# A change to a kernel

A Trainium2 kernel in raw Bass. Each change is traced through the code before it is run; then its result is given, and at the end why.

## The inputs

From the reference program:

~~~python
D_MODEL = 1024
BATCH = 1
SEQ = 512
DEPTH = 1
D_MIX = 2 * D_MODEL
SSD_INNER = D_MIX // 2
SSD_HEAD_DIM = 64
SSD_HEADS = SSD_INNER // SSD_HEAD_DIM
SSD_GROUPS = 2
SSD_HEADS_PER_GROUP = SSD_HEADS // SSD_GROUPS
SSD_STATE = 128
CONV_WIDTH = 4
CONV_DIM = SSD_INNER + 2 * SSD_GROUPS * SSD_STATE
CHUNK = 128
POOL_WINDOWS = (2, 4, 8, 16)
POOL_WIDTH = D_MIX - SSD_INNER
POOL_GROUP_DIM = POOL_WIDTH // len(POOL_WINDOWS)
IN_PROJ_DIM = SSD_INNER + CONV_DIM + SSD_HEADS + POOL_WIDTH
MEM_LEN = 256
XATTN_HEADS = 4
XATTN_HEAD_DIM = D_MODEL // XATTN_HEADS
D_FF = int(math.ceil((8 * D_MODEL / 3) / 256) * 256)
EPS = 1e-6
DEPTH_2 = 2
N_A_LAYERS = DEPTH_2 // 2
N_B_LAYERS = DEPTH_2 - N_A_LAYERS
HEAD_DIM = 64
SB_HEADS = D_MODEL // HEAD_DIM
NSA_HEADS = D_MODEL // HEAD_DIM
NSA_KV_GROUPS = 4
NSA_HPG = NSA_HEADS // NSA_KV_GROUPS
CMP_LEN = 32
CMP_STRIDE = 16
CMP_HIDDEN = 256
SEL_LEN = 64
SEL_TOPK = 16
WINDOW = 512
D_FF_2 = 4 * D_MODEL
ROPE_THETA = 500000.0
def setup_inputs(seed=0):
    out = dict(first_inputs(seed))
    for name, value in second_inputs(seed + 1).items():
        if name != "x":
            out[name + "_2"] = value
    return out
def setup_inputs(seed=0):
    import zlib
    import numpy as np
    out = dict(_drawn_inputs(seed))
    spreads = {}
    factors = {'conv_b': 2.851,
     'd_skip': 6.62,
     'ssd_norm': 4.462,
     'pool_scale': 4.826,
     'xattn_norm': 8.0,
     'mem_norm': 8.0,
     'ffn_norm': 4.197,
     'kv_norm_2': 8.0,
     'cmp_pos_2': 2.78,
     'nsa_gate_b_2': 7.194,
     'final_norm_2': 2.87}
    for name, (base, spread) in spreads.items():
        noise = np.random.default_rng([zlib.crc32(name.encode()), seed]).standard_normal(out[name].shape)
        drawn = base * np.exp(spread * noise) if base else spread * noise
        out[name] = __import__('jax').numpy.asarray(drawn.astype(out[name].dtype))
    for name, factor in factors.items():
        out[name] = (out[name] * factor).astype(out[name].dtype)
    return out
~~~

## The kernel

This version passes the check below. Parts that the changes do not touch are left out, as marked.

~~~python
import concourse.bass as bass
from concourse import mybir
import numpy as np
F = mybir.dt.float32
I32 = mybir.dt.int32
R = mybir.dt.float32r
BF = mybir.dt.bfloat16
ALU = mybir.AluOpType
ACT = mybir.ActivationFunctionType
AX = mybir.AxisListType
S, D, ML = 512, 1024, 256
NEG = -1.0e30
# ... lines 13 to 32 left out
        at, w = CONST[name]
# ... lines 34 to 46 left out
        at = CONST["CNT"][0] + 16 * n
# ... lines 48 to 51 left out
        at = CONST["NEGM"][0] + 32 * b
# ... lines 53 to 69 left out
class Mark:
    def __init__(self, lane, sem, by=1):
        self.lane, self.sem, self.by, self.n, self.values, self.final = lane, sem, by, 0, {}, False
    def up(self, *key):
        self.n += self.by
        self.lane.last = (self.sem, self.n)
        if key:
            assert not self.final or self.values[key] == self.n, (self.sem.name, key)
            assert self.final or key not in self.values, (self.sem.name, key)
            self.values[key] = self.n
        return self.sem, self.by
    def name(self, *key):
        self.values[key] = self.n
    def at(self, *key):
        if not self.final:
            return self.sem, self.by
        return self.sem, self.values[key]
    def now(self):
        return self.sem, self.n
class Skipped:
    def then_inc(self, sem, by):
        return None
# ... lines 92 to 96 left out
    def wait_ge(self, sem, value):
        if self.seen.get(sem.name, 0) < value:
            self.seen[sem.name] = value
            if self.e is not None:
                self.e.wait_ge(sem, value)
# ... lines 102 to 121 left out
        self.copy = e.copy if e else self.skip
# ... lines 123 to 133 left out
class Buf:
    def __init__(self, t, *freed):
        self.t, self.freed = t, list(freed)
class Ring:
    def __init__(self, bufs):
        self.bufs, self.i = bufs, 0
    def next(self):
        b = self.bufs[self.i % len(self.bufs)]
        self.i += 1
        return b
class Pair:
    def __init__(self, hi, lo):
        self.hi, self.lo = hi, lo
def program(nc, A, cols_d, const_d, out_d):
    NR, NH = 5, 4
# ... lines 149 to 155 left out
    def sb(name, shape, dt=F):
        t = nc.alloc_sbuf_tensor_at(name, shape, dt, offset=base[0])
        base[0] += size(shape, dt)
        assert base[0] <= limit, (name, base[0], limit)
        return t
    class Phase:
        def __init__(self, at, tag):
            self.at, self.tag = at, tag
        def sb(self, name, shape, dt=F):
            t = nc.alloc_sbuf_tensor_at(f"{self.tag}_{name}", shape, dt, offset=self.at)
            self.at += size(shape, dt)
            assert self.at <= limit, (name, self.at, limit)
            return t
    cols = sb("cols", [128, NCOLS])
    cst = sb("cst", [128, CONST["TRI"][0]])
    maskb = sb("maskb", [128, 4, 128], BF)
    Ib = sb("Ib", [128, 128], BF)
# ... lines 173 to 176 left out
    WH = [sb(f"wh{i}", [128, 1024], R) for i in range(NH)]
    WL = [sb(f"wl{i}", [128, 1024], R) for i in range(NH)]
    XAT = base[0]
    X = Pair(sb("XH", [128, 8, S], R), sb("XL", [128, 8, S], R))
# ... lines 181 to 184 left out
    tmp = Ring([Buf(sb(f"tmp{i}", [128, S])) for i in range(4)])
# ... lines 186 to 189 left out
    PS = [Buf(nc.alloc_psum_tensor(f"ps{i}", [128, 512], F)) for i in range(8)]
    psr = Ring(PS[0:7])
    NB = PS[7]
# ... lines 193 to 203 left out
    w_hi, w_lo = mark(a_, "weights_hi"), mark(v_, "weights_lo")
    x_hi, x_lo = mark(a_, "x_hi"), mark(v_, "x_lo")
    h_new, v_made = mark(v_, "h_new"), mark(v_, "dve_made")
    a_made, g_made = mark(a_, "act_made"), mark(g_, "pool_made")
    act_squared = mark(a_, "act_squared")
    proj, turned = mark(pe_, "projected"), mark(pe_, "turned")
    summed, scored, mixed = mark(pe_, "summed"), mark(pe_, "scored"), mark(pe_, "mixed")
    def col(name, k, n=1, p=128):
        at, _ = COLS[name]
        return cols[0:p, at + k:at + k + n]
    def con(name, p0=0, p1=128, a=0, b=None):
        at, w = CONST[name]
        return cst[p0:p1, at + a:at + (w if b is None else b)]
    use = {}
    def plan(buf, ev, *freed):
        assert ev not in use, ev
        use[ev] = (buf.t, buf.freed)
        buf.freed = list(freed)
    def take(e, ev):
        t, freed = use[ev]
        for m, key in freed:
            e.wait_ge(*m.at(*key))
        return t
    def got(ev):
        return use[ev][0]
# ... lines 229 to 232 left out
    RW, RI, U, UI, plain_units = [], {}, [], {}, set()
# ... lines 234 to 239 left out
        UI[name] = len(U)
        U.append((kind, r, shape))
        return UI[name]
    def unit(name, ap, plain=False):
# ... lines 244 to 252 left out
        before = pairs_of.get("last")
# ... lines 254 to 366 left out
    def shaped(t, i):
        k, n = U[i][2]
        return t[:, 0:k * n].rearrange("p (k n) -> p k n", k=k)
# ... lines 370 to 390 left out
    def act_weights(e, upto):
        for i in range(nexts["hi"], min(upto + 1, len(U))):
            nexts["hi"] = i + 1
            if i in plain_units:
                continue
            wait_source(e, i)
            if i >= NH:
                e.wait_ge(*proj.at("unit", i - NH))
            e.copy(shaped(WH[i % NH], i), source(i)).then_inc(*w_hi.up(i))
    def dve_weights(e, upto):
        for i in range(nexts["lo"], min(upto + 1, len(U))):
            nexts["lo"] = i + 1
            if i in plain_units:
                continue
            wait_source(e, i)
            e.wait_ge(*w_hi.at(i))
            e.tensor_tensor(shaped(WL[i % NH], i), source(i), shaped(WH[i % NH], i).bitcast(F),
                            ALU.subtract).then_inc(*w_lo.up(i))
    def pool_sums(e, name, turned):
        a, b, q0, before = pairs_of[name]
# ... lines 411 to 429 left out
    def mm(e, out, a, b, start, stop):
        return e.matmul(out, a, b, start=start, stop=stop, skip_group_check=True)
    def project(e, name, x, tag, out, key, nk=8, c=0, k0=0, n=S, m=128):
        i = UI[name]
        e.wait_ge(*w_lo.at(i))
        wh, wl = shaped(WH[i % NH], i), shaped(WL[i % NH], i)
        for k in range(nk):
            e.wait_ge(*x_lo.at(tag, k0 + k))
# ... lines 438 to 444 left out
    def act_hi(e, x, tag, k, src, scale=None, n=S):
        if scale is None:
            e.copy(x.hi[:, k, 0:n], src).then_inc(*x_hi.up(tag, k))
# ... lines 448 to 450 left out
        hi, lo = x.hi[:, k, 0:n], x.lo[:, k, 0:n]
# ... lines 452 to 471 left out
    def plan_square(n, k):
        if k == 0:
            plan(acc, ("acc", n), (summed, (n,)))
        else:
            plan(sqr.next(), ("sq", n, k), (summed, (n,)) if lone(n, k) else (g_made, ("acc", n, k)))
# ... lines 477 to 488 left out
    def act_square(e, n, k, src):
        e.activation(square_of(e, n, k)[:, :], src, ACT.Square).then_inc(*act_squared.up(n, k))
    def pool_add(e, n, k, squared):
        if k and not lone(n, k):
            a = got(("acc", n))
            e.wait_ge(*squared.at(n, 0))
            e.wait_ge(*squared.at(n, k))
            if k > 1:
                e.wait_ge(*g_made.at("acc", n, k - 1))
            e.tensor_tensor(a[:, :], a[:, :], got(("sq", n, k))[:, :], ALU.add).then_inc(*g_made.up("acc", n, k))
    def pe_sum(e, n):
# ... lines 500 to 503 left out
        if n == "end":
            e.wait_ge(*act_squared.at(n, 7))
# ... lines 506 to 522 left out
    def dve_diag(e, n):
        d = take(e, ("diag", n))
        e.wait_ge(*v_made.at("inv", n))
        e.tensor_tensor(d[:, :].rearrange("p (i c) -> p i c", i=4), con("I").unsqueeze(1).to_broadcast([128, 4, 128]),
                        inv(n).unsqueeze(2).to_broadcast([128, 4, 128]), ALU.mult).then_inc(*v_made.up("diag", n))
    def pe_spread(e, n):
# ... lines 529 to 532 left out
        f.then_inc(*mixed.up("spread", n))
    def act_rs(e, n, readers):
        e.wait_ge(*mixed.at("spread", n))
        for m, key in readers:
            e.wait_ge(*m.at(*key))
        e.copy(rs[:, :], got(("spread", n))[:, :]).then_inc(*a_made.up("rs", n))
# ... lines 539 to 541 left out
    def add_h(e, ver, was, o, src):
        e.wait_ge(*h_new.at(was, o))
        e.tensor_tensor(H[:, o, :], H[:, o, :], src, ALU.add).then_inc(*h_new.up(ver, o))
    xt = Phase(PH0, "p0").sb("xt", [128, 4, D])
    xv = A["x"][0].rearrange("(i p) d -> p i d", p=128)
    p0 = Phase(PH0 + 49152, "p0")
# ... lines 548 to 551 left out
        at = CONST[name][0] - CONST["TRI"][0]
# ... lines 553 to 560 left out
    def act_keep(e, k):
        e.wait_ge(*x_lo.at("mix", k))
        e.copy(H[:, k, :], got(("x", k))[:, :]).then_inc(*a_made.up("hx", k))
# ... lines 564 to 595 left out
    def pe_start_piece(e, k):
        i = UI["v0"]
        t = got(("mix", 0)) if k else take(e, ("mix", 0))
        e.wait_ge(*w_lo.at(i))
        e.wait_ge(*x_lo.at("mix", k))
        wh, wl = shaped(WH[i % NH], i), shaped(WL[i % NH], i)
# ... lines 602 to 604 left out
        if k == 7:
            f.then_inc(*proj.up("mix", 0))
# ... lines 607 to 624 left out
    def dve_start(e):
        e.memset(maskb[:, :, :], 0.0).then_inc(*v_made.up("awake"))
# ... lines 627 to 642 left out
        e.tensor_copy(Ib[:, :], con("I"))
# ... lines 644 to 649 left out
    ph = Phase(PH0, "mx")
# ... lines 651 to 654 left out
    xc = ph1.sb("xc", [128, 4, D])
    bc = ph.sb("bc", [128, 4, S])
    btok = ph.sb("btok", [128, 4, 2, 128])
    cb = ph.sb("cb", [128, 2, S])
    r2 = ph.at
    yp = Pair(ph.sb("yh", [128, 4, S], R), ph.sb("yl", [128, 4, S], R))
    prev = Phase(r2, "mz").sb("prev", [128, 3, D])
    zt = ph.sb("z", [128, 8, S])
    pads = Ring([Buf(ph.sb(f"pad{i}", [128, 528])) for i in range(2)])
    dtt = ph.sb("dtt", [128, 10, 64])
    early = Phase(PH0 + 4 * 8 * S * 4, "mv")
# ... lines 666 to 674 stand in the diff
    JM += [("op", 0, o, m) for o in range(4) for m in range(2)]
    JM += [("pool", g, m) for g in (2, 3) for m in range(2)]
    JM += [("xbc", 0), ("xbc", 1)]
    JM += [("op", 1, o, m) for o in range(4) for m in range(2)]
    JM += [("xbc", k) for k in range(2, 8)]
    JM += [("z", k) for k in range(8)]
    NM = len(JM) - 5
    LAG = 4
    NZ = {k: NM - 3 + k for k in range(8)}
    NOP = {half: max(n for n, j in enumerate(JM) if j[:2] == ("op", half)) for half in range(2)}
    NPOOL = max(n for n, j in enumerate(JM) if j[0] == "pool")
    def mix_unit(n):
        kind, *a = JM[n]
        return kind + "".join(str(i) for i in (a[:2] if kind == "op" else a[:1]))
    def plan_mix_evict(n):
        kind, *a = JM[n]
        if kind == "dt":
            plan(tmp.next(), ("dts",), (turned, ("dt",)))
        elif kind == "v":
            plan(pads5.next(), ("pad", n), (v_made, ("pooled", a[0])))
            plan(sums.next(), ("vsum", a[0]), (v_made, ("pooled", a[0])))
        elif kind == "xbc":
            ring = pads5 if a[0] >= 8 else pads
            plan(ring.next(), ("pad", n), (v_made, ("conv", a[0])))
            plan(tmp.next(), ("co", n), (a_made, ("conv", a[0])))
        elif kind == "z" and a[0] < 6:
            plan(sqr.next(), ("zt", n), (a_made, ("z", a[0])))
    def plan_mix_late(n):
# ... lines 703 to 707 left out
        elif kind == "xbc":
            k = a[0]
            freed = (v_made, ("xc", k)) if k < 8 else (v_made, ("btok", k - 8)) if k < 10 else (a_made, ("cb", k - 10))
            plan(psr.next(), ("turn", n), freed)
    def mix_bank_freed(n):
        kind, *a = JM[n]
        if kind == "pool":
            return x_lo, (f"yp{a[0] // 2}", 2 * (a[0] % 2) + a[1])
        if kind == "op":
            return h_new, (f"p{a[0]}", 2 * a[1] + a[2])
        return v_made, ("scaled", n)
    NCG = [(c, g) for g in range(2) for c in range(3)]
    def evicted_at(n):
# ... lines 721 to 726 stand in the diff
            if n == 0:
                plan(tmp.next(), ("dtw",), (proj, ("mix", JM.index(("dt",)))))
            if n == 2:
                plan_spread("n1")
            for b in evicted_at(n):
                plan_mix_evict(b)
            for b in late_at(n):
                plan_mix_late(b)
            if n == 23:
                plan(NB, ("dtsum",), (a_made, ("ed",)), (v_made, ("adiff",)))
            if n == 29:
                plan(NB, ("cpT",), (a_made, ("cp",)))
        plan_mix_evict(NM - 1)
        for n in range(NM - LAG, NM):
            plan_mix_late(n)
        for cg in NCG[0:3]:
            plan(tmp.next(), ("xd", *cg), (mixed, ("state", *cg)))
        plan(psr.next(), ("mix", NM), mix_bank_freed(NM))
        for n, cg in enumerate(NCG):
            plan(psr.next(), ("state", *cg), (v_made, ("prev", *cg)))
            if n + 3 < 6:
                plan(tmp.next(), ("xd", *NCG[n + 3]), (mixed, ("state", *NCG[n + 3])))
            if n % 2 and n < 5:
                j = NM + 1 + n // 2
# ... lines 751 to 777 stand in the diff
        kind, *a = JM[n]
        t = take(e, ("mix", n))
        name, key = mix_unit(n), ("mix", n)
        if kind == "pool":
            g, m = a
            project(e, name, dp, "dp", t[:, :], key, nk=2, c=128 * m, k0=2 * g)
        elif kind == "op":
            half, o, m = a
            project(e, name, yp, f"yp{half}", t[:, :], key, nk=4, c=128 * m)
        elif kind == "dt":
            w = step_weights()
            e.wait_ge(*v_made.at("dtw"))
            for k in range(8):
                e.wait_ge(*h_x(k)[0].at(*h_x(k)[1]))
            for k in range(8):
                r = 32 * (k % 4)
                f = mm(e, t[r:r + 32, :], w[:, k, :], H[:, k, :], k < 4, k >= 4)
            f.then_inc(*proj.up(*key))
            if not proj.final:
                proj.name("unit", UI["dt"])
        else:
            project(e, name, X, "mix", t[:, :], key)
# ... lines 800 to 807 left out
    def pe_mix_late(e, n):
# ... lines 809 to 816 left out
        elif kind == "xbc":
            k = a[0]
            t = take(e, ("turn", n))
            e.wait_ge(*a_made.at("conv", k))
            if k >= 10:
                g = k - 10
                for c in range(4):
                    f = mm(e, t[:, 128 * c:128 * c + 128], bc[:, g, 128 * c:128 * c + 128],
                           bc[:, 2 + g, 128 * c:128 * c + 128], True, True)
                f.then_inc(*scored.up("cb", g))
            else:
                src = bc[:, k - 8, :] if k >= 8 else xsf[:, k, :]
                f = turns(e, t, [(128 * c, 128, src[:, 128 * c:128 * c + 128], con("I")) for c in range(4)])
                f.then_inc(*turned.up("xbc", k))
    def tcol(i, p=128):
# ... lines 832 to 863 stand in the diff
                pe_mix_job(e, n)
            if n == 2:
                e.wait_ge(*cst_in.at(0))
                pe_spread(e, "n1")
            for b in late_at(n):
                pe_mix_late(e, b)
            if n == 23:
                t = take(e, ("dtsum",))
                e.wait_ge(*v_made.at("dt"))
                mm(e, t[:, 0:64], con("TU"), tcol(1), True, True).then_inc(*scored.up("acs"))
            if n == 25:
                t = got(("dtsum",))
                e.wait_ge(*v_made.at("acs"))
                mm(e, t[:, 64:128], con("LAST"), tcol(2), True, True).then_inc(*scored.up("last"))
            if n == 29:
# ... lines 879 to 885 stand in the diff
        pe_mix_job(e, NM)
        for n, (c, g) in enumerate(NCG):
            t = take(e, ("state", c, g))
            e.wait_ge(*g_made.at("xd", c, g))
            e.wait_ge(*v_made.at("btok", g))
# ... lines 891 to 905 stand in the diff
        e.wait_ge(*v_made.at("dt4"))
        e.activation(tcol(5), tcol(4), ACT.Abs).then_inc(*a_made.up("abs"))
        e.wait_ge(*a_made.at("abs"))
        e.activation(tcol(5), tcol(5), ACT.Exp, scale=-1.0).then_inc(*a_made.up("eabs"))
        e.activation(tcol(8)[:, 0:16], col("a_log", 0, 16), ACT.Exp).then_inc(*a_made.up("alog"))
    def act_mix_late(e, n):
# ... lines 912 to 916 left out
        elif kind == "xbc" and a[0] >= 10:
            g = a[0] - 10
            e.wait_ge(*scored.at("cb", g))
            e.copy(cb[:, g, :], got(("turn", n))[:, :]).then_inc(*a_made.up("cb", g))
    def act_mix_tap(e, n):
        kind, *a = JM[n]
        if kind == "xbc":
            k = a[0]
            if k == 0:
                e.wait_ge(*proj.at("mix", NPOOL))
# ... lines 927 to 929 left out
    def act_mix_evict(e, n):
        kind, *a = JM[n]
        if kind == "xbc":
            k = a[0]
            o = got(("co", n))
            e.wait_ge(*v_made.at("conv", k))
            dst = bc[:, k - 8, :] if k >= 8 else xsf[:, k, :]
            e.activation(dst, o[:, :], ACT.Silu, bias=col("conv_b", k)).then_inc(*a_made.up("conv", k))
        elif kind == "pool":
            k = 2 * a[0] + a[1]
            e.wait_ge(*proj.at("mix", n))
            if k >= 4:
                e.wait_ge(*proj.at("mix", NOP[0]))
# ... lines 943 to 949 left out
    def act_mix(e):
        for n in range(NM):
# ... lines 952 to 967 left out
                act_step(e)
            if n == 26:
                e.wait_ge(*scored.at("last"))
                e.activation(tcol(9), got(("dtsum",))[:, 64:128], ACT.Exp).then_inc(*a_made.up("ed"))
                e.wait_ge(*v_made.at("adiff"))
# ... lines 973 to 979 stand in the diff
        act_mix_evict(e, NM)
# ... lines 981 to 1004 stand in the diff
    def act_y(e, j):
        e.wait_ge(*v_made.at("y", j))
        if j == 0:
            e.wait_ge(*proj.at("mix", NZ[7]))
        act_hi(e, X, "y", j, xsf[:, j, :], col("ssd_norm", j))
        act_square(e, "y", j, xsf[:, j, :])
    def dve_mix_evict(e, n):
        kind, *a = JM[n]
        if kind == "pool":
            return
        bank = got(("mix", n))
        e.wait_ge(*proj.at("mix", n))
        if kind == "dt":
            t = take(e, ("dts",))
            scaled(e, "n1", t[:, :], bank).then_inc(*v_made.up("scaled", n))
        elif kind in ("v", "xbc"):
            t = take(e, ("pad", n))
            scaled(e, "n1", t[:, 16:528], bank).then_inc(*v_made.up("scaled", n))
        elif kind == "op":
            half, o, m = a
            o = 2 * o + m
            if half == 0:
                e.wait_ge(*h_x(o)[0].at(*h_x(o)[1]))
                e.tensor_tensor(H[:, o, :], H[:, o, :], bank[:, :], ALU.add).then_inc(*h_new.up("p0", o))
            else:
                add_h(e, "p1", "p0", o, bank[:, :])
        elif a[0] < 6:
            t = take(e, ("zt", n))
            scaled(e, "n1", t[:, :], bank).then_inc(*v_made.up("scaled", n))
        else:
            e.wait_ge(*g_made.at("vsum", 7))
            e.wait_ge(*v_made.at("pooled", 7))
            e.wait_ge(*v_made.at("conv", 11))
            e.wait_ge(*a_made.at("conv", 11))
            scaled(e, "n1", zt[:, a[0], :], bank).then_inc(*v_made.up("scaled", n))
    def dve_mix_conv(e, n):
        kind, *a = JM[n]
        if kind == "xbc":
# ... lines 1043 to 1046 left out
            for j in range(1, 4):
                f = e.scalar_tensor_tensor(o[:, :], t[:, 13 + j:525 + j], col("conv_w", 12 * j + k), o[:, :],
                                           ALU.mult, ALU.add)
                if j < 3:
                    f.then_inc(*v_made.up())
                    e.wait_ge(*v_made.now())
            f.then_inc(*v_made.up("conv", k))
        elif kind == "pool":
            k = 2 * a[0] + a[1]
            e.wait_ge(*proj.at("mix", n))
            dve_lo(e, yp, f"yp{k // 4}", k % 4, got(("mix", n))[:, :], col("pool_scale", k))
    def dve_step(e, part):
        if part == 0:
            e.wait_ge(*turned.at("dt"))
            bias = col("dt_bias", 0, 16).unsqueeze(1).to_broadcast([128, 4, 16])
            e.tensor_tensor(tv(4), got(("dtT",))[:, 0:64].rearrange("p (c h) -> p c h", c=4), bias,
                            ALU.add).then_inc(*v_made.up("dt4"))
        elif part == 1:
            e.wait_ge(*v_made.at("dt4"))
            e.wait_ge(*a_made.at("eabs"))
            e.tensor_scalar(tcol(6), tcol(5), 2.0, None, ALU.add).then_inc(*v_made.up())
            e.wait_ge(*v_made.now())
            e.reciprocal(tcol(6), tcol(6)).then_inc(*v_made.up())
            e.wait_ge(*v_made.now())
            e.tensor_tensor(tcol(5), tcol(5), tcol(6), ALU.mult).then_inc(*v_made.up())
            e.wait_ge(*v_made.now())
            e.tensor_tensor(tcol(6), tcol(5), tcol(5), ALU.mult).then_inc(*v_made.up())
            e.wait_ge(*v_made.now())
            e.tensor_scalar(tcol(7), tcol(6), 2.0 / 15, 2.0 / 13, ALU.mult, ALU.add).then_inc(*v_made.up("poly"))
        else:
            e.wait_ge(*v_made.at("poly"))
            for m in (11, 9, 7) if part == 2 else (5, 3, 1):
                e.tensor_tensor(tcol(7), tcol(7), tcol(6), ALU.mult).then_inc(*v_made.up())
                e.wait_ge(*v_made.now())
                e.tensor_scalar(tcol(7), tcol(7), 2.0 / m, None, ALU.add).then_inc(*v_made.up())
                e.wait_ge(*v_made.now())
            if part == 3:
                e.tensor_tensor(tcol(7), tcol(7), tcol(5), ALU.mult).then_inc(*v_made.up())
                e.wait_ge(*v_made.now())
                e.scalar_tensor_tensor(tcol(0), tcol(4), 0.0, tcol(7), ALU.max, ALU.add).then_inc(*v_made.up())
                e.wait_ge(*v_made.now())
                e.wait_ge(*a_made.at("alog"))
                av = dtt[:, 8, 0:16].unsqueeze(1).to_broadcast([128, 4, 16])
                e.scalar_tensor_tensor(tv(1), tv(0), -1.0, av, ALU.mult, ALU.mult).then_inc(*v_made.up("dt"))
    def dve_mix_late(e, n):
        kind, *a = JM[n]
        if kind == "v":
# ... lines 1094 to 1099 left out
            e.wait_ge(*v_made.now())
# ... lines 1101 to 1105 left out
        elif kind == "xbc":
            k = a[0]
            t = got(("turn", n))
            if k < 8:
                e.wait_ge(*turned.at("xbc", k))
                e.wait_ge(*v_made.at("dt"))
                e.wait_ge(*proj.at("mix", NPOOL))
# ... lines 1113 to 1115 left out
                e.tensor_tensor(dst, src, dd.unsqueeze(3).to_broadcast([128, 4, 2, 64]),
                                ALU.mult).then_inc(*v_made.up("xc", k))
# ... lines 1118 to 1122 left out
    def dve_state(e, c, g):
# ... lines 1124 to 1126 left out
        e.wait_ge(*mixed.at("state", c, g))
        e.wait_ge(*a_made.at("ed"))
        if c == 0:
            e.wait_ge(*proj.at("mix", NOP[1]))
            e.tensor_copy(dst, bt[:, :]).then_inc(*v_made.up("prev", c, g))
        else:
            e.wait_ge(*v_made.at("prev", c - 1, g))
            e.tensor_tensor(dst.rearrange("p (h d) -> p h d", h=8),
                            prev[:, c - 1, 512 * g:512 * g + 512].rearrange("p (h d) -> p h d", h=8),
                            edc[:, c, 8 * g:8 * g + 8].unsqueeze(2).to_broadcast([128, 8, 64]),
                            ALU.mult).then_inc(*v_made.up())
            e.wait_ge(*v_made.now())
            e.tensor_tensor(dst, dst, bt[:, :], ALU.add).then_inc(*v_made.up("prev", c, g))
    def dve_sum_parts(e):
        e.wait_ge(*v_made.at("acs"))
        e.tensor_copy(cpt[:, :, 0:16], tv(2)).then_inc(*v_made.up())
        for n in range(2):
# ... lines 1144 to 1151 stand in the diff
        e.wait_ge(*a_made.at("seg", h))
        e.wait_ge(*a_made.at("cb", g))
        e.tensor_tensor(sg[:, :], got(("hs", h))[:, :], cb[:, g, :], ALU.mult).then_inc(*v_made.up("segcb", h))
    def dve_head_y(e, j):
        e.wait_ge(*mixed.at("y", 2 * j + 1))
        e.wait_ge(*a_made.at("conv", j))
        y = got(("yb", j))
        e.scalar_tensor_tensor(y[:, :], xsf[:, j, :], col("d_skip", j), y[:, :], ALU.mult,
                               ALU.add).then_inc(*v_made.up("yd", j))
        e.wait_ge(*v_made.at("yd", j))
        e.wait_ge(*a_made.at("z", j))
        e.tensor_tensor(xsf[:, j, :], y[:, :], zt[:, j, :], ALU.mult).then_inc(*v_made.up("y", j))
    def dve_y(e, j):
        e.wait_ge(*v_made.at("y", j))
        dve_lo(e, X, "y", j, xsf[:, j, :], col("ssd_norm", j))
    def dve_mix(e):
        for b in pads5.bufs:
# ... lines 1169 to 1179 stand in the diff
            e.tensor_tensor(dsel[:, :], dsel[:, :], con("I", a=a, b=a + 16), ALU.add).then_inc(*v_made.up())
        for n in range(NM):
            if n > 2:
                dve_mix_evict(e, n - 1 if n > 3 else 0)
            dve_weights(e, UI[mix_unit(n)] + 2)
# ... lines 1185 to 1198 left out
            if n == 24:
                t = got(("dtsum",))
                e.wait_ge(*scored.at("acs"))
                e.tensor_copy(tcol(2), t[:, 0:64]).then_inc(*v_made.up("acs"))
            if n == 26:
                t = got(("dtsum",))
                e.wait_ge(*scored.at("last"))
# ... lines 1206 to 1209 left out
        dve_mix_evict(e, NM - 1)
        for n in range(NM - LAG, NM):
            dve_mix_late(e, n)
        dve_weights(e, UI[mix_unit(NM)] + 2)
        for n, (c, g) in enumerate(NCG):
            dve_state(e, c, g)
            if n % 2 and n < 5:
                j = NM + 1 + n // 2
# ... lines 1218 to 1234 stand in the diff
    def pool_mix(e):
        e.wait_ge(*v_made.at("pads"))
        for k in range(8):
            n_v = JM.index(("v", k))
            src, step = got(("pad", n_v)), 1
# ... lines 1240 to 1242 left out
            for n in range(k // 2 + 1):
# ... lines 1244 to 1246 left out
                if n < k // 2:
                    f.then_inc(*g_made.up())
                    e.wait_ge(*g_made.now())
# ... lines 1250 to 1253 left out
        dec = tv(6)
        for c, g in NCG:
            for k in range(4 * g, 4 * g + 4):
                e.wait_ge(*v_made.at("xc", k))
            t = take(e, ("xd", c, g))
            e.tensor_tensor(t[:, :].rearrange("p (h d) -> p h d", h=8),
# ... lines 1260 to 1276 stand in the diff
    mst = Phase(PH0 + 92672, "mm").sb("mst", [128, 8])
    mt = Phase(PH0 + 4 * 8 * S * 4 + 8192, "mm").sb("mt", [128, 2, D])
    phm = Phase(PH0 + 4 * 8 * S * 2, "mm")
    mp = Pair(phm.sb("mh", [128, 8, ML], R), phm.sb("ml", [128, 8, ML], R))
    CHUNKS = {o: {4: range(0, 2), 5: range(2, 5), 6: range(5, 8)}.get(o, ()) for o in range(8)}
# ... lines 1282 to 1311 left out
    def act_mix_out(e):
        fence(e, "heads")
        for o in range(8):
# ... lines 1315 to 1327 left out
            if o == 2:
                scr = take(e, ("memsq",))
# ... lines 1330 to 1354 left out
    def dve_mix_out(e):
        fence(e, "heads")
        for o in range(8):
# ... lines 1358 to 1366 left out
            if o == 2:
                e.wait_ge(*a_made.at("memsq", 1, 1))
                m2 = mst[:, 0:4].rearrange("p (i j) -> p i j", j=2)
                e.tensor_tensor(mst[:, 4:6], m2[:, :, 0], m2[:, :, 1], ALU.add).then_inc(*v_made.up("memsum"))
# ... lines 1371 to 1382 left out
    ph = Phase(PH0 + 2 * 4 * 8 * S + 2 * 4 * 8 * ML, "xa")
# ... lines 1384 to 1392 left out
    def pe_tokens(e, tag, units, x, xtag, width, nt, k2, between={}):
        banks = [take(e, ("tok", tag, t)) for t in range(nt)]
        k = 0
        for n, name in enumerate(units):
            i = UI[name]
            e.wait_ge(*w_lo.at(i))
            wh, wl = shaped(WH[i % NH], i), shaped(WL[i % NH], i)
# ... lines 1400 to 1416 left out
    def act_tokens(e, tag, dst, width, nt, scale=None):
        for t in range(nt):
            e.wait_ge(*proj.at("tok", tag, t))
            src = got(("tok", tag, t))[:, 0:width]
            if scale is None:
                e.copy(dst(t), src).then_inc(*a_made.up("tok", tag, t))
# ... lines 1423 to 1468 left out
    def pe_xattn_q(e, n):
# ... lines 1470 to 1474 left out
        e.wait_ge(*w_lo.at(i))
        wh, wl = shaped(WH[i % NH], i), shaped(WL[i % NH], i)
# ... lines 1477 to 1484 left out
    def pe_xattn_out(e, o, k0, k1):
        i = UI[f"xo{o}"]
        t = take(e, ("xoo", o)) if k0 == 0 else got(("xoo", o))
        e.wait_ge(*w_lo.at(i))
        wh, wl = shaped(WH[i % NH], i), shaped(WL[i % NH], i)
# ... lines 1490 to 1742 left out
    class Ffn:
# ... lines 1744 to 1780 left out
                    plan(tiles.next(), (self.tag, "up", c + m), (x_lo, (f"{self.tag}{g}", c + m - self.c0(g))))
# ... lines 1782 to 1784 left out
        def plan(self, late):
            for n, (kind, g, c) in enumerate(self.jobs):
                if self.paired(n):
                    plan(psr.next(), (self.tag, "A", n), (v_made, (self.tag, "sum_b", n)))
                    plan(psr.next(), (self.tag, "C", n), (v_made, (self.tag, "sum_a", n)))
                else:
                    freed = (h_new, (f"{self.tag}{g}", c)) if kind == "down" else (v_made, (self.tag, n))
                    plan(psr.next(), (self.tag, n), freed)
                if n == 1:
                    plan_spread(self.norm)
                if n >= 1:
                    self.plan_evict(n - 1)
                if late and n >= 3 and self.jobs[n - 3][:2] == ("down", self.last):
                    late(self.jobs[n - 3][2])
            if late:
                for k in (5, 6, 7):
                    late(k)
        def product(self, e, n, part, q, w, out, x, first):
            e.wait_ge(*w_lo.at(q))
            wh, wl = shaped(WH[q % NH], q), shaped(WL[q % NH], q)
# ... lines 1805 to 1907 left out
        def act(self, e, before, after, late=None):
# ... lines 1909 to 1993 left out
        def dve(self, e, before, after, late=None):
# ... lines 1995 to 2058 left out
    ph = Phase(XAT, "st")
# ... lines 2060 to 2062 left out
    ph = Phase(PH0 + 32768, "st")
# ... lines 2064 to 2073 left out
    after = [(mixed, ("spread", "one"))]
# ... lines 2075 to 2130 left out
    def pe_stick_qk(e, n):
# ... lines 2132 to 2138 left out
        wh, wl = shaped(WH[i % NH], i), shaped(WL[i % NH], i)
# ... lines 2140 to 2147 left out
    def pe_stick_project(e, o, k0, k1):
# ... lines 2149 to 2151 left out
        wh, wl = shaped(WH[i % NH], i), shaped(WL[i % NH], i)
# ... lines 2153 to 2161 left out
    def pe_stick_scores(e, n):
# ... lines 2163 to 2166 left out
        for m in range(2):
            p0 = 64 * m
# ... lines 2169 to 2203 left out
    def pe_first_qk(e):
        banks = [take(e, ("sqk", o)) for o in QK[0:2]]
        for k in range(8):
            e.wait_ge(*x_lo.at("st", k))
            xh, xl = XB.hi[:, k, :], XB.lo[:, k, :]
            for n, o in enumerate(QK[0:2]):
                i = UI[f"sq{o}"]
                e.wait_ge(*w_lo.at(i))
                wh, wl = shaped(WH[i % NH], i), shaped(WL[i % NH], i)
# ... lines 2213 to 2327 left out
        hi, lo = got(("Lh", n)), take(e, ("Ll", n))
# ... lines 2329 to 2338 left out
        hi, lo = sum_parts(n)
# ... lines 2340 to 2348 left out
        hi, lo = got(("Lh", n - 1))[:, :, last], got(("Ll", n - 1))[:, :, last]
# ... lines 2350 to 2363 left out
    def dve_stick(e):
# ... lines 2365 to 2406 left out
        def add(o):
# ... lines 2408 to 2449 left out
    ph = Phase(PH0 + 8 * S * 8, "ns")
# ... lines 2451 to 2453 left out
    ph = Phase(pkl.at, "ns")
# ... lines 2455 to 2480 left out
    scr, ptr = Ring(PS[0:4]), Ring(PS[4:6])
# ... lines 2482 to 2637 left out
        cc, at = c // 4, 32 * (c % 4)
# ... lines 2639 to 2665 left out
        k, at = kd[kind], slice(128 * i, 128 * i + 128)
# ... lines 2667 to 2697 left out
    def pe_nsa_tokens(e, kind, half):
# ... lines 2699 to 2701 left out
        wh, wl = shaped(WH[i % NH], i), shaped(WL[i % NH], i)
# ... lines 2703 to 2715 left out
    def pe_last_query(e, half):
# ... lines 2717 to 2719 left out
        wh, wl = shaped(WH[i % NH], i), shaped(WL[i % NH], i)
# ... lines 2721 to 2771 left out
        e.tensor_tensor(gsel[:, :], con("I", 0, 128, 16, 64), con("I", 0, 128, 80, 128), ALU.add)
# ... lines 2773 to 2951 left out
        w, at = got(("nm", n)), 16 * (1 + kind) + 2 * c
# ... lines 2953 to 2968 left out
    def dve_nsa(e):
# ... lines 2970 to 3090 left out
                e.tensor_copy(ptc[:, 2 + cc, 31:S], got(("cpt", 1, cc))[:, 31:S]).then_inc(*v_made.up("cpt", 1, cc))
# ... lines 3092 to 3095 left out
        def add(o):
# ... lines 3097 to 3286 left out
        at, w = COLS[name]
# ... lines 3288 to 3315 left out
~~~

## The check

Each version is built for the chip and then run in the instruction-level simulator with its race detector on. The run must end, and the outputs must be finite and agree with the reference within bounds. A version can fail by a data race, a semaphore race, a deadlock, NaN or inf, wrong values, a read of memory that it has not written, or a refusal by the build. The simulator fills memory that was never written with NaN and refuses most reads of bytes that still belong to an earlier tile.

## Change 1, to the kernel above

~~~diff
--- before.py
+++ after.py
@@ -666,9 +666,11 @@
     pads5 = Ring(pads.bufs + [Buf(early.sb(f"p{i}", [128, 528])) for i in range(3)])
     sums = Ring([Buf(early.sb(f"s{i}", [128, 528])) for i in range(4)])
     halves = [Buf(ph.sb(f"ps{i}", [128, 528])) for i in range(2)]
-    cp, cpt = ph.sb("cp", [48, S], BF), ph.sb("cpt", [128, 4, 48], BF)
-    sel = ph.sb("sel", [48, 2, 16], BF)
+    cp, cpt = ph.sb("cp", [112, S], BF), ph.sb("cpt", [128, 4, 112], BF)
+    sel = ph.sb("sel", [112, 2, 16], BF)
     dsel = ph.sb("dsel", [128, 16])
+    more = [ph.sb(f"more{i}", [128, S]) for i in range(2)]
+    more += [Phase(r2 + 4 * 3 * D + 4 * S * i, f"mz{i}").sb("more", [128, S]) for i in range(2)]
     JM = [("v", k) for k in range(3)] + [("dt",)] + [("v", k) for k in range(3, 8)]
     JM += [("xbc", 8), ("xbc", 9), ("pool", 0, 0), ("pool", 0, 1)]
     JM += [("xbc", 10), ("pool", 1, 0), ("pool", 1, 1), ("xbc", 11)]
@@ -721,6 +723,12 @@
         return range(0) if n < 3 else range(3) if n == 3 else (n - 1,)
     def late_at(n):
         return [j for j in range(n) if n - j == (3 if JM[j][0] == "v" else LAG)]
+    FILL = {0: [(NM + 3, 0, 4)], 1: [(NM + 3, 4, 8)], 2: [(NM + 4, 0, 2)], 7: [(NM + 4, 6, 8)]}
+    FILL.update({i: [(NM + 4, i - 1, i)] for i in range(3, 7)})
+    def pair_of(i):
+        return 2 * i, 2 * i + 1
+    def rows(h):
+        return slice(64 * (h % 2), 64 * (h % 2) + 48)
     def plan_mix():
         for n in range(NM):
             plan(psr.next(), ("mix", n), mix_bank_freed(n))
@@ -751,27 +759,27 @@
                 plan(psr.next(), ("mix", j), mix_bank_freed(j))
                 plan_mix_evict(j - 1)
         plan_mix_evict(NM + 2)
-        five = Ring(PS[0:5])
         scr = [Buf(b.t[:, 0:512], (v_made, ("conv", 7)), (g_made, ("vsum", 7)), (a_made, ("conv", 7)))
                for b in pads.bufs + halves]
-        tmp8 = Ring(tmp.bufs + scr)
+        scr += [Buf(t, (proj, ("mix", NOP[1]))) for t in more]
+        heads, four = Ring(tmp.bufs + scr), Ring(PS[0:4])
+        for i in range(10):
+            if 1 <= i < 9:
+                for h in pair_of(i - 1):
+                    plan(heads.next(), ("sg", h), (mixed, ("y", h)))
+            if i < 8:
+                for h in pair_of(i):
+                    plan(four.next(), ("hs", h), (v_made, ("segcb", h)))
+                    plan(heads.next(), ("eb", h), (mixed, ("y", h)))
+            for n, k0, k1 in FILL.get(i, ()):
+                if k0 == 0:
+                    plan({NM + 3: PS[4], NM + 4: NB}[n], ("mix", n), mix_bank_freed(n))
+                if k1 == 8:
+                    plan_mix_evict(n)
+            if i >= 2:
+                plan(PS[5 + i % 2], ("yb", i - 2), (v_made, ("y", i - 2)))
+                plan_square("y", i - 2)
         plan_sum("y")
-        for h in range(18):
-            if h < 2:
-                plan(five.next(), ("mix", NM + 3 + h), mix_bank_freed(NM + 3 + h))
-            if h in (1, 2):
-                plan_mix_evict(NM + 2 + h)
-            if h < 16:
-                plan(five.next(), ("hs", h), (v_made, ("segcb", h)))
-                plan(tmp8.next(), ("eb", h), (mixed, ("y", h)))
-            if 1 <= h < 17:
-                plan(tmp8.next(), ("sg", h - 1), (mixed, ("y", h - 1)))
-            if h >= 2 and h % 2 == 0:
-                j = h // 2 - 1
-                plan(PS[5 + j % 2], ("yb", j), (v_made, ("y", j)))
-            if h >= 4 and h % 2 == 0:
-                plan_square("y", h // 2 - 2)
-        plan_square("y", 7)
         tmp.i = 0
         plan_mix_out()
     def pe_mix_job(e, n):
@@ -832,32 +840,56 @@
         return dtt[0:p, i, :]
     def tv(i):
         return dtt[:, i, :].rearrange("p (c h) -> p c h", c=4)
-    def pe_head_a(e, h):
-        t = take(e, ("hs", h))
-        e.wait_ge(*a_made.at("cp"))
-        mm(e, t[:, :], sel[:, 0, h:h + 1].to_broadcast([48, 128]), cp[:, :], True, False).then_inc(*scored.up("a", h))
-    def pe_head_m(e, h):
-        t = got(("hs", h))
-        e.wait_ge(*a_made.at("ea", h))
+    def pe_heads_a(e, i):
+        for h in pair_of(i):
+            t, r = take(e, ("hs", h)), rows(h)
+            e.wait_ge(*a_made.at("cp"))
+            f = mm(e, t[:, :], sel[r, 0, h:h + 1].to_broadcast([48, 128]), cp[r, :], True, False)
+        f.then_inc(*scored.up("a", i))
+    def pe_heads_m(e, i):
+        for h in pair_of(i):
+            e.wait_ge(*a_made.at("ea", h))
         for c in range(4):
             at = slice(128 * c, 128 * c + 128)
-            mm(e, t[:, at], cp[:, at], sel[:, 1, h:h + 1].to_broadcast([48, 128]), False, False)
-        mm(e, t[:, :].rearrange("p (c l) -> p c l", c=4), Ib[:, :], maskb[:, 0, :].unsqueeze(1).to_broadcast([128, 4, 128]),
-           False, True).then_inc(*scored.up("seg", h))
-    def pe_head_b(e, h):
-        g, p0 = h // 8, 64 * (h % 2)
-        o = take(e, ("yb", h // 2)) if h % 2 == 0 else got(("yb", h // 2))
-        eb, sg = got(("eb", h)), got(("sg", h))
-        e.wait_ge(*g_made.at("ce", h))
-        e.wait_ge(*v_made.at("segcb", h))
-        e.wait_ge(*v_made.at("xc", h // 2))
+            for h in pair_of(i):
+                r = rows(h)
+                mm(e, got(("hs", h))[:, at], cp[r, at], sel[r, 1, h:h + 1].to_broadcast([48, 128]), False, False)
+        for h in pair_of(i):
+            t = got(("hs", h))[:, :].rearrange("p (c l) -> p c l", c=4)
+            mm(e, t, Ib[:, :], maskb[:, 0, :].unsqueeze(1).to_broadcast([128, 4, 128]), False, True).then_inc(
+                *scored.up("seg", h))
+    def pe_heads_b(e, i):
+        g, o = i // 4, take(e, ("yb", i))
+        for h in pair_of(i):
+            e.wait_ge(*g_made.at("ce", h))
+            e.wait_ge(*v_made.at("segcb", h))
+        e.wait_ge(*v_made.at("xc", i))
         e.wait_ge(*v_made.at("prev", 2, g))
         for c in range(4):
-            out = o[p0:p0 + 64, 128 * c:128 * c + 128]
-            f = mm(e, out, xc[:, c, 64 * h:64 * h + 64], sg[:, 128 * c:128 * c + 128], c == 0, c == 0)
+            at = slice(128 * c, 128 * c + 128)
+            for h in pair_of(i):
+                p0, d = 64 * (h % 2), slice(64 * h, 64 * h + 64)
+                f = mm(e, o[p0:p0 + 64, at], xc[:, c, d], got(("sg", h))[:, at], c == 0, c == 0)
             if c:
-                f = mm(e, out, prev[:, c - 1, 64 * h:64 * h + 64], eb[:, 128 * c:128 * c + 128], False, True)
-        f.then_inc(*mixed.up("y", h))
+                for h in pair_of(i):
+                    p0, d = 64 * (h % 2), slice(64 * h, 64 * h + 64)
+                    f = mm(e, o[p0:p0 + 64, at], prev[:, c - 1, d], got(("eb", h))[:, at], False, True)
+        f.then_inc(*mixed.up("y", 2 * i + 1))
+        if not mixed.final:
+            mixed.name("y", 2 * i)
+    def pe_mix_piece(e, n, k0, k1):
+        name = mix_unit(n)
+        i, t = UI[name], take(e, ("mix", n)) if k0 == 0 else got(("mix", n))
+        e.wait_ge(*w_lo.at(i))
+        wh, wl = shaped(WH[i % NH], i), shaped(WL[i % NH], i)
+        for k in range(k0, k1):
+            mm(e, t[:, :], wh[:, k, :], X.hi[:, k, :], k == 0, False)
+            mm(e, t[:, :], wh[:, k, :], X.lo[:, k, :], False, False)
+            f = mm(e, t[:, :], wl[:, k, :], X.hi[:, k, :], False, k == 7)
+        if k1 == 8:
+            f.then_inc(*proj.up("mix", n))
+            if not proj.final:
+                proj.name("unit", i)
     def pe_mix(e):
         for n in range(NM):
             if n:
@@ -879,7 +911,7 @@
                 t = take(e, ("cpT",))
                 e.wait_ge(*v_made.at("cpt"))
                 for c in range(4):
-                    f = mm(e, t[0:48, 128 * c:128 * c + 128], cpt[:, c, :], Ib[:, :], True, True)
+                    f = mm(e, t[0:112, 128 * c:128 * c + 128], cpt[:, c, :], Ib[:, :], True, True)
                 f.then_inc(*turned.up("cp"))
         for n in range(NM - LAG, NM):
             pe_mix_late(e, n)
@@ -891,15 +923,15 @@
             mm(e, t[:, :], btok[:, c, g, :], got(("xd", c, g))[:, :], True, True).then_inc(*mixed.up("state", c, g))
             if n % 2 and n < 5:
                 pe_mix_job(e, NM + 1 + n // 2)
-        for h in range(19):
-            if h < 2:
-                pe_mix_job(e, NM + 3 + h)
-            if h < 16:
-                pe_head_a(e, h)
-            if 1 <= h < 17:
-                pe_head_m(e, h - 1)
-            if h >= 3:
-                pe_head_b(e, h - 3)
+        for i in range(10):
+            if 1 <= i < 9:
+                pe_heads_m(e, i - 1)
+            if i < 8:
+                pe_heads_a(e, i)
+            for piece in FILL.get(i, ()):
+                pe_mix_piece(e, *piece)
+            if i >= 2:
+                pe_heads_b(e, i - 2)
         pe_.end("heads")
         pe_mix_out(e)
     def act_step(e):
@@ -973,7 +1005,7 @@
                 e.activation(tcol(6), tcol(6), ACT.Exp).then_inc(*a_made.up("decay"))
             if n == 30:
                 e.wait_ge(*turned.at("cp"))
-                e.copy(cp[:, :], got(("cpT",))[0:48, :]).then_inc(*a_made.up("cp"))
+                e.copy(cp[:, :], got(("cpT",))[0:112, :]).then_inc(*a_made.up("cp"))
         act_mix_evict(e, NM - 1)
         act_weights(e, UI[mix_unit(NM)] + 2)
         act_weights(e, UI[mix_unit(NM + 1)] + 2)
@@ -981,24 +1013,25 @@
         act_weights(e, UI[mix_unit(NM + 2)] + 2)
         act_mix_evict(e, NM + 1)
         act_mix_evict(e, NM + 2)
-        for h in range(19):
-            if h < 2:
-                act_weights(e, UI[mix_unit(NM + 3 + h)] + 2)
-            if h < 16:
-                et = take(e, ("eb", h))
-                e.wait_ge(*scored.at("a", h))
-                e.activation(et[:, :], got(("hs", h))[:, :], ACT.Exp).then_inc(*a_made.up("ea", h))
-            if 1 <= h < 17:
-                b = h - 1
-                t = got(("hs", b))
-                e.wait_ge(*scored.at("seg", b))
-                e.activation(t[:, :], t[:, :], ACT.Exp).then_inc(*a_made.up("seg", b))
-            if h == 16:
+        for i in range(10):
+            if i < 2:
+                act_weights(e, UI[mix_unit(NM + 3 + i)] + 2)
+            if 1 <= i < 9:
+                for h in pair_of(i - 1):
+                    t = got(("hs", h))
+                    e.wait_ge(*scored.at("seg", h))
+                    e.activation(t[:, :], t[:, :], ACT.Exp).then_inc(*a_made.up("seg", h))
+            if i < 8:
+                e.wait_ge(*scored.at("a", i))
+                for h in pair_of(i):
+                    et = take(e, ("eb", h))
+                    e.activation(et[:, :], got(("hs", h))[:, :], ACT.Exp).then_inc(*a_made.up("ea", h))
+            if i == 8:
                 for k in (6, 7):
                     e.wait_ge(*v_made.at("scaled", NZ[k]))
                     e.activation(zt[:, k, :], zt[:, k, :], ACT.Silu).then_inc(*a_made.up("z", k))
-            if h >= 5 and h % 2:
-                act_y(e, (h - 5) // 2)
+            if i >= 3:
+                act_y(e, i - 3)
         act_y(e, 7)
         a_.end("heads")
         act_mix_out(e)
@@ -1144,8 +1177,9 @@
             e.wait_ge(*v_made.now())
             e.tensor_tensor(tv(4), tv(2 + 2 * n), cpt[:, :, 16 * n:16 * n + 16], ALU.subtract).then_inc(*v_made.up())
             e.wait_ge(*v_made.now())
-            f = e.tensor_copy(cpt[:, :, 16 * n + 16:16 * n + 32], tv(4))
-            f.then_inc(*(v_made.up("cpt") if n else v_made.up()))
+            e.tensor_copy(cpt[:, :, 16 * n + 16:16 * n + 32], tv(4)).then_inc(*v_made.up())
+        e.wait_ge(*v_made.now())
+        e.tensor_copy(cpt[:, :, 64:112], cpt[:, :, 0:48]).then_inc(*v_made.up("cpt"))
     def dve_head_m(e, h):
         g = h // 8
         sg = take(e, ("sg", h))
@@ -1169,11 +1203,17 @@
             f = e.memset(b.t[:, 0:16], 0.0)
         f.then_inc(*v_made.up("pads"))
         e.wait_ge(*v_made.at("pads"))
-        e.tensor_tensor(sel[:, 0, :], con("I", 0, 48, 0, 16), con("I", 0, 48, 16, 32), ALU.add).then_inc(*v_made.up())
-        e.wait_ge(*v_made.now())
-        e.tensor_tensor(sel[:, 0, :], sel[:, 0, :], con("I", 0, 48, 32, 48), ALU.add).then_inc(*v_made.up())
-        e.wait_ge(*v_made.now())
-        e.tensor_scalar(sel[:, 1, :], sel[:, 0, :], -1.0, None, ALU.mult).then_inc(*v_made.up("sel"))
+        e.memset(cpt[:, :, 48:64], 0.0).then_inc(*v_made.up())
+        for p in (0, 64):
+            r = slice(p, p + 48)
+            e.tensor_tensor(sel[r, 0, :], con("I", p, p + 48, p, p + 16), con("I", p, p + 48, p + 16, p + 32),
+                            ALU.add).then_inc(*v_made.up())
+            e.wait_ge(*v_made.now())
+            e.tensor_tensor(sel[r, 0, :], sel[r, 0, :], con("I", p, p + 48, p + 32, p + 48), ALU.add).then_inc(
+                *v_made.up())
+            e.wait_ge(*v_made.now())
+            f = e.tensor_scalar(sel[r, 1, :], sel[r, 0, :], -1.0, None, ALU.mult)
+            f.then_inc(*(v_made.up("sel") if p else v_made.up()))
         e.tensor_tensor(dsel[:, :], con("I", a=0, b=16), con("I", a=32, b=48), ALU.add).then_inc(*v_made.up())
         for a in (64, 96):
             e.wait_ge(*v_made.now())
@@ -1218,17 +1258,19 @@
                 dve_weights(e, UI[mix_unit(j)] + 2)
                 dve_mix_evict(e, j - 1)
         dve_mix_evict(e, NM + 2)
-        for h in range(19):
-            if h < 2:
-                dve_weights(e, UI[mix_unit(NM + 3 + h)] + 2)
-            if h in (1, 2):
-                dve_mix_evict(e, NM + 2 + h)
-            if 1 <= h < 17:
-                dve_head_m(e, h - 1)
-            if h >= 4 and h % 2 == 0:
-                dve_head_y(e, h // 2 - 2)
-            if h >= 5 and h % 2:
-                dve_y(e, (h - 5) // 2)
+        for i in range(10):
+            if i < 2:
+                dve_weights(e, UI[mix_unit(NM + 3 + i)] + 2)
+            for n, k0, k1 in FILL.get(i - 1, ()):
+                if k1 == 8:
+                    dve_mix_evict(e, n)
+            if 1 <= i < 9:
+                for h in pair_of(i - 1):
+                    dve_head_m(e, h)
+            if i >= 3:
+                dve_y(e, i - 3)
+            if i >= 2:
+                dve_head_y(e, i - 2)
         dve_y(e, 7)
         v_.end("heads")
         dve_mix_out(e)
@@ -1260,17 +1302,15 @@
                             xc[:, c, 512 * g:512 * g + 512].rearrange("p (h d) -> p h d", h=8),
                             dec[:, c, 8 * g:8 * g + 8].unsqueeze(2).to_broadcast([128, 8, 64]),
                             ALU.mult).then_inc(*g_made.up("xd", c, g))
-        for h in range(19):
-            if 1 <= h < 17:
-                b = h - 1
-                et = got(("eb", b))
-                e.wait_ge(*a_made.at("ea", b))
-                e.wait_ge(*a_made.at("conv", 10 + b // 8))
-                e.tensor_tensor(et[:, :], bc[:, 2 + b // 8, :], et[:, :], ALU.mult).then_inc(*g_made.up("ce", b))
-            if h >= 5 and h % 2 and h != 15:
-                pool_add(e, "y", (h - 5) // 2, act_squared)
-            if h == 16:
-                pool_add(e, "y", 5, act_squared)
+        for i in range(10):
+            if i < 8:
+                for h in pair_of(i):
+                    et = got(("eb", h))
+                    e.wait_ge(*a_made.at("ea", h))
+                    e.wait_ge(*a_made.at("conv", 10 + i // 4))
+                    e.tensor_tensor(et[:, :], bc[:, 2 + i // 4, :], et[:, :], ALU.mult).then_inc(*g_made.up("ce", h))
+            if i >= 3:
+                pool_add(e, "y", i - 3, act_squared)
         pool_add(e, "y", 7, act_squared)
         g_.end("heads")
         pool_mix_out(e)
~~~

### Trace

1. The hunks, in diff order.
- Tiles: `cp` goes to [112, S], `cpt` to [128, 4, 112], `sel` to [112, 2, 16]. There are four new `more` tiles of 2048 bytes, two at the end of `ph` and two at `r2 + 12288` and `r2 + 14336`.
- `FILL`, `pair_of` and `rows` are new.
- Plan: a 12-slot ring `heads`, `four` = PS[0:4], NM+3 in PS[4], NM+4 in NB, and `yb` in PS[5]/PS[6].
- PE: heads are issued by pairs, and `pe_mix_piece` splits projections NM+3 and NM+4.
- `cpT` becomes 112 rows, and ACT's `cp` copy follows.
- ACT, DVE and Pool loops run `range(10)` over pairs.
- `cpt` gets columns 48:64 zeroed and 64:112 copied. `sel` is built at rows 0 and 64.

2. Are the new operands written before use? `e.memset(cpt[:, :, 48:64], 0.0)` fills the gap, and `cpt[:, :, 64:112]` is copied after a wait on `v_made.now()`. Then `"cpt"` is raised and PE waits on it. `cp[0:112]` is therefore fully defined. `sel` rows 48 to 63 stay unwritten, but `rows(h)` gives 0:48 or 64:112 only. For p = 64 the identity slice is rows 64:112, columns 64:80, 80:96 and 96:112, which is the same selector as at p = 0. The selector closes.

3. Do the two row tiles share a bank? Even heads use rows 0:48 and write PS0 or PS2. Odd heads use rows 64:112 and write PS1 or PS3. The Trainium skill forbids different row tiles in one bank at the same time, and these interleaved products lie in different banks. The later `Ib` product uses all rows in each bank. It follows that head's own products, and the Trainium skill says matmuls start and complete in program order.

4. Do the interleaved halves of `yb` spoil the written bits? At c = 0, head 2i starts on partitions 0:64 and head 2i+1 on 64:128, each clearing only its own two quadrants. For c = 1 to 3, the `xc` product lands on clear bits and overwrites, and `prev` adds. The values hold. One increment follows the last product, and `mixed.name("y", 2 * i)` gives the even head the same count. PE completion order makes that sound.

5. Do `more[2]` and `more[3]` overlap live data? `prev` takes r2 to r2+12288 and `yl` takes r2+8192 to r2+16384, so the new tiles lie on `yl` k = 2 and 3. Their first user waits on `(proj, ("mix", NOP[1]))`, the last reader of `yp` half 1. That overlap closes. The end of `ph` grows by 4096 bytes plus 512 for `cpt`. `limit` is in omitted lines, so the total cannot be formed.

6. Does the 12-slot ring stall? Slots go i=0: eb0, eb1 in 0,1; i=1: sg0, sg1, then eb2, eb3 in 2 to 5; i=2: 6 to 9; i=3: sg4, sg5 in 10,11, then eb6, eb7 in 0,1. ACT's take of eb6 needs `mixed y 0`, given by `pe_heads_b(0)` at PE i=2. That needs `segcb` 0,1 from DVE i=1 and `ce` 0,1 from Pool i=0. At i=4, eb8 reuses slot 4, which needs y 2 from PE i=3. The ring itself has no cycle.

7. Where do the two late projections finish? `NM = len(JM) - 5` and the last eight jobs are z0 to z7, so NM+3 is z6 and NM+4 is z7. `NZ[7]` = NM - 3 + 7 = NM+4. Its pieces by `FILL` are i=2: k 0:2; i=3: 2:3; i=4: 3:4; i=5: 4:5; i=6: 5:6; i=7: 6:8. Only `if k1 == 8:` raises `proj.up("mix", n)`, so `proj ("mix", NM+4)` is raised at PE i=7. Before the change, the whole job was issued at h=1.

8. Who waits on that value early? `act_y` is unchanged: `if j == 0: e.wait_ge(*proj.at("mix", NZ[7]))`. It protects X, which z7 still reads and `act_hi(e, X, "y", j, ...)` overwrites. The new ACT loop calls `act_y(e, i - 3)` for i >= 3, so `act_y(0)` stands at the end of ACT i=3. Can PE reach i=7 without ACT passing that point?

9. The trips with real pairs:
- ACT i=3: seg exps of heads 4,5; `ea` of heads 6,7; then `act_y(0)` waits for `y 0`. DVE gives that at i=2 after `mixed y 1`. ACT then waits for `proj NM+4`.
- PE i=3: `heads_m(2)`, `heads_a(3)`, piece k=2, `heads_b(1)`.
- PE i=4: `heads_m(3)` needs `ea` 6,7, which are present. `heads_a(4)` takes PS0, PS1 after `segcb` 4,5, and ACT's seg 4,5 came before its stall. Then piece k=3 and `heads_b(2)`.
- PE i=5: `pe_heads_m(e, 4)` begins with `e.wait_ge(*a_made.at("ea", h))` for h = 8, 9. ACT writes these at i=4, after `act_y(0)`.
- PE therefore stops at the head of i=5, with pieces k = 4 to 7 of z7 unissued.

10. Could the wait already be met or skipped? `wait_ge` skips only if ACT's `seen` for this semaphore is at least the value. z7 is the last projection of the mix phase, and no printed ACT wait before i=3 names a later one. `proj` counts upward in PE order, and no other engine raises it. PE is one in-order stream, so pieces behind the stalled wait cannot go first. Nothing breaks the cycle: ACT waits for PE i=7, and PE i=5 waits for ACT i=4.

11. Remaining places. DVE evicts NM+3 at i=2 and NM+4 at i=8, and ACT's Silu of z6, z7 at i=8 follows the scaled waits. DVE's `dve_y(0)` at i=3 needs a `y` value and probably `x_hi`, so it would also stall behind `act_y(0)`. The weights up to UI[z7]+2 need only the z5 unit released. NB is free after `a_made cp`. None of these fails sooner.

12. Weighing: numerics, row tiles and overlaps hold in the printed lines, and the space limit is unseen. The cycle between ACT's `act_y(0)` at i=3 and PE's `heads_m(4)` at i=5 is certain on every schedule. The forecast is a deadlock in the head loop.

Verdict before the run: it deadlocks (chance of passing: 3 in 100).

### Result

The version deadlocked.

~~~text
DeadlockException: Deadlock detected!
simulate(): machine quiescent with 16 timeline(s) still parked — deadlock:
  Core 0: PE waits for ACT, ACT waits for PE.
  Core 0: PE is stuck at I-1501 (EventSemaphore, just before ker
~~~

## Trying a fix

Steps 7 to 10 found it. "PE waits for ACT, ACT waits for PE" is `act_y(0)` waiting for `proj` of NM+4, raised at PE i=7, against `pe_heads_m(4)` waiting for `ea` 8. I-1501 is likely that wait; its line is cut. NM+4 must finish before PE i=5.

~~~diff
--- before.py
+++ after.py
@@ -724,6 +724,5 @@
     def late_at(n):
         return [j for j in range(n) if n - j == (3 if JM[j][0] == "v" else LAG)]
-    FILL = {0: [(NM + 3, 0, 4)], 1: [(NM + 3, 4, 8)], 2: [(NM + 4, 0, 2)], 7: [(NM + 4, 6, 8)]}
-    FILL.update({i: [(NM + 4, i - 1, i)] for i in range(3, 7)})
+    FILL = {0: [(NM + 3, 0, 4)], 1: [(NM + 3, 4, 8)], 2: [(NM + 4, 0, 2)], 3: [(NM + 4, 2, 5)], 4: [(NM + 4, 5, 8)]}
     def pair_of(i):
         return 2 * i, 2 * i + 1
~~~

Up to its piece of NM+4, PE i=4 newly waits only for `ea` 6,7 and `segcb` 4,5, all made before ACT and DVE reach `act_y(0)` and `dve_y(0)` in round 3. It then raises the awaited `proj`, so both streams move on. All eight k of NM+4 are still covered once, and DVE evicts it at i=5, before the Silu at i=8. The later rounds and the new scratch overlaps have never run; a race hidden in left-out lines is the main risk. Chance of passing: 80 in 100.

The patched version passed the check.

The run confirms that the deadlock is gone; the patched version was not run on a chip. It cures the fault: `act_y(0)` keeps its guard on X. It gives up the pieces of PE trips 5 to 7. "must finish before PE i=5" holds only while that wait ends ACT i=3. "the new scratch overlaps have never run" is false: `dve_head_m` writes slots 10 and 11 before `dve_y(0)` in DVE i=3.

## Why change 1 failed

The rule comes from the code: each engine's stream is in order, so two waits satisfied only by instructions behind each other never end. The Trainium skill's page on debugging hangs lists unsatisfiable semaphore waits as a hang cause, so a chip would hang too (not run).

Before the change, `pe_mix_job` issued the whole z7 projection at h=1, ahead of the heads that ACT had yet to serve.

The trace in hindsight. The forecast before the first run was right. Steps 7 to 10 decided it. The trip ranges of `FILL`, the ring slots and the 4096 plus 512 bytes recount correctly.

The space limit in step 5 rested on left-out lines; the program was built and reached the simulator, which settles it. In step 11 "probably `x_hi`" was a guess about `dve_lo`, left out and not needed. The patched version's pass supports steps 2 to 6 as far as the simulator checks, since it keeps those tiles, row groups and rings; it settles nothing about the chip.

To carry over. When a projection is split into pieces spread over later loop trips and its completion count moves to the last piece, find every wait on that count and check that its engine need not pass it before the producer can issue that last piece.
